# A change to a kernel

A Trainium2 kernel in raw Bass. Each change is traced through the code before it is run; then its result is given, and at the end why.

## The inputs

From the reference program:

~~~python
D_MODEL = 1024
BATCH = 1
SEQ = 512
DEPTH = 2
DEC_BATCH = 1
DEC_SEQ = 32
PAST_LEN = 256
CHUNK = 64
HEAD_DIM = 64
N_HEADS_A = 8
N_HEADS_B = 8
WIDTH_A = N_HEADS_A * HEAD_DIM
WIDTH_B = N_HEADS_B * HEAD_DIM
MIX_WIDTH = WIDTH_A + WIDTH_B
IDX_HEADS = 8
IDX_DIM = 64
TOPK_MAX = 256
Q_BLOCK = 128
N_BUCKETS = 32
T5_MAX_DISTANCE = 128
D_FF = 2816
CONV_WIDTH = 3
EPS = 1e-6
PROJ_SPLITS = (WIDTH_A, WIDTH_A, WIDTH_A, WIDTH_B, WIDTH_B, WIDTH_B, IDX_HEADS * IDX_DIM, IDX_DIM, IDX_HEADS)
PROJ_WIDTH = 3 * WIDTH_A + 3 * WIDTH_B + IDX_HEADS * IDX_DIM + IDX_DIM + IDX_HEADS
kernel_name = "hybrid_stickbreaking_dsa_convffn_step"
_drawn_inputs = setup_inputs
def setup_inputs(seed: int = 0) -> dict:
    key = jax.random.key(seed)
    ks = jax.random.split(key, 20)
    f32 = jnp.float32
    nrm = lambda k, shape, s=1.0: jax.random.normal(k, shape, f32) * s
    return {
        "x_prompt": nrm(ks[0], (BATCH, SEQ, D_MODEL)),
        "x_sample": nrm(ks[1], (DEC_BATCH, DEC_SEQ, D_MODEL)),
        "cache_a_k": nrm(ks[2], (DEPTH, DEC_BATCH, PAST_LEN, N_HEADS_A, HEAD_DIM)),
        "cache_a_v": nrm(ks[3], (DEPTH, DEC_BATCH, PAST_LEN, N_HEADS_A, HEAD_DIM)),
        "cache_b_k": nrm(ks[4], (DEPTH, DEC_BATCH, PAST_LEN, N_HEADS_B, HEAD_DIM)),
        "cache_b_v": nrm(ks[5], (DEPTH, DEC_BATCH, PAST_LEN, N_HEADS_B, HEAD_DIM)),
        "cache_idx_k": nrm(ks[6], (DEPTH, DEC_BATCH, PAST_LEN, IDX_DIM)),
        "state_ffn_conv": nrm(ks[7], (DEPTH, DEC_BATCH, CONV_WIDTH - 1, 2 * D_FF)),
        "rel_bias": nrm(ks[8], (N_BUCKETS, N_HEADS_B), 0.5),
        "norm1": 1.0 + nrm(ks[9], (DEPTH, D_MODEL), 0.01),
        "w_in": nrm(ks[10], (DEPTH, D_MODEL, PROJ_WIDTH), D_MODEL ** -0.5),
        "q_norm": 1.0 + nrm(ks[11], (DEPTH, HEAD_DIM), 0.01),
        "k_norm": 1.0 + nrm(ks[12], (DEPTH, HEAD_DIM), 0.01),
        "w_out": nrm(ks[13], (DEPTH, MIX_WIDTH, D_MODEL), MIX_WIDTH ** -0.5),
        "norm2": 1.0 + nrm(ks[14], (DEPTH, D_MODEL), 0.01),
        "w_up": nrm(ks[15], (DEPTH, D_MODEL, 2 * D_FF), D_MODEL ** -0.5),
        "conv_w": nrm(ks[16], (DEPTH, CONV_WIDTH, 2 * D_FF), CONV_WIDTH ** -0.5),
        "conv_b": nrm(ks[17], (DEPTH, 2 * D_FF), 0.01),
        "w_down": nrm(ks[18], (DEPTH, D_FF, D_MODEL), D_FF ** -0.5),
    }
def setup_inputs(seed=0):
    import zlib
    import numpy as np
    out = dict(_drawn_inputs(seed))
    spreads = {}
    factors = {'q_norm': 8.0, 'k_norm': 6.074, 'norm2': 3.924, 'conv_b': 4.445}
    for name, (base, spread) in spreads.items():
        noise = np.random.default_rng([zlib.crc32(name.encode()), seed]).standard_normal(out[name].shape)
        drawn = base * np.exp(spread * noise) if base else spread * noise
        out[name] = __import__('jax').numpy.asarray(drawn.astype(out[name].dtype))
    for name, factor in factors.items():
        out[name] = (out[name] * factor).astype(out[name].dtype)
    return out
~~~

## The kernel

This version passes the check below. Parts that the changes do not touch are left out, as marked.

~~~python
from contextlib import ExitStack
import math
import numpy as np
import concourse.bass as bass
from concourse import mybir
F32 = mybir.dt.float32
F32R = mybir.dt.float32r
BF16 = mybir.dt.bfloat16
ALU = mybir.AluOpType
ACT = mybir.ActivationFunctionType
P = 128
DM, SEQ, DEPTH, DEC, PAST = 1024, 512, 2, 32, 256
CHUNK, HD, NH, IDX_HEADS = 64, 64, 8, 8
DFF = 2816
EPS = 1e-6
N_BUCKETS, T5_MAX = 32, 128
TOK = SEQ + DEC
HALF = TOK // 2
KT = DM // P
PAIRS = NH // 2
QB = SEQ // P
KS = PAST + DEC
SKB = 3
TOPK_P = min(256, SEQ // 4)
TOPK_S = min(256, (PAST + DEC) // 4)
FT = DFF // P
PARTS = [8, 8, FT - 16]
UFT = 2 * FT
BIG = float(2.0 ** 100)
OUTSIDE = -3.0e38
TAKEN = -3.35e38
TAKEN_MAX = -3.2e38
EARLY = 3
AHEAD = KT - 2
X_CHUNKS = 4
LINE = 640
REL0 = 511
ZCAP = 40.0
COLS = [SEQ - c * P for c in range(QB)]
WOFF = [sum((b + 1) * P for b in range(c)) for c in range(QB + 1)]
def t5_bucket_of(rel):
    half, exact = N_BUCKETS // 2, N_BUCKETS // 4
    base = half if rel > 0 else 0
    n = abs(rel)
    if n < exact:
        return base + n
    large = exact + int(np.float32(np.log(np.float32(n / exact)) / np.float32(math.log(T5_MAX / exact)))
                        * np.float32(half - exact))
    return base + min(large, half - 1)
def constants():
    k, q = np.arange(P)[:, None], np.arange(P)[None, :]
    ident = (k == q)
    f = np.stack([ident, np.ones((P, P)), (k // HD == q // HD), (k + q == P - 1)]).astype(np.float32)
    neg = np.stack([-(k >= q).astype(np.float32), -np.ones((P, P))]).astype(np.float32)
    rep = (k % DEC == q % DEC) & (k < DEC)
    b = np.stack([ident, np.where(k >= q, -BIG, 0.0), rep]).astype(np.float32)
    hot = np.zeros((N_BUCKETS, LINE), np.float32)
    for r in range(LINE):
        hot[t5_bucket_of(r - REL0), r] = 1.0
    return f, neg, b, hot
class Events:
    def __init__(self, sem, keys, by=1):
        by_layer = keys if isinstance(keys, dict) else {l: keys for l in range(DEPTH)}
        self.sem = sem
        self.nth = {}
        for l in range(DEPTH):
            for k in by_layer[l]:
                assert (l, k) not in self.nth
                self.nth[(l, k)] = (len(self.nth) + 1) * by
        self.total = len(self.nth) * by
    def at(self, layer, key):
        return self.nth[(layer, key)]
    def last(self, layer, key):
        return self.nth[(layer - 1, key)]
def product(kind, i):
    return [("G", kind, i, 0), ("G", kind, i, 1)]
B_TILES = [(2 * p + e, b) for p in range(PAIRS) for b in range(QB) for e in range(2)] + [("s", 0), ("s", 1)]
def a_phase():
    fill = [("aq", 1), ("ak", 1), ("aq", 2), ("ak", 2), ("aq", 3), ("ak", 3), ("bv", 0), ("bv", 1), ("bv", 2)]
    halves = [half for u in fill for half in product(*u)]
    turn, leave = [("T", "av", PAIRS - 1), ("T", "ak", 0)], []
    def take():
        half = halves.pop(0)
        if half[3] == 1:
            leave.append(("E", *half[1:3]))
        return [half]
    def left():
        unit = leave.pop(0)
        if unit[1] in ("ak", "bv"):
            turn.append(("T", *unit[1:]))
        return [unit]
    def turned():
        return [turn.pop(0)] if turn else []
    s = []
    for h in range(NH - 2):
        s += [("AZ", h), ("AP", h)] + ([("AW", h // 2 - 1)] if h % 2 == 0 and h else []) + take() + take() + left() + [("TOPK", 1 + h % 2), ("AS", h)]
        s += (turned() if h % 2 == 0 else []) + [("AX", h)] + (turned() if h % 2 == 0 else [])
        s += take() + (left() if h % 2 else [])
        if h == NH - 3:
            s += turned()
    assert not halves and not leave
    bq, bk, bq1 = product("bq", 0), product("bk", 0), product("bq", 1)
    s += [("AZ", 6), ("AP", 6), ("AW", 2)] + turn + [bq[0], bq[1], ("E", "bq", 0), ("S", "bq", 0), ("AS", 6), ("AX", 6)]
    s += [("N", "bq", 0), ("Y", "bq", 0), bk[0], ("M", "bq", 0), ("W", "bq", 0), ("AZ", 7), ("AP", 7), bk[1], bq1[0]]
    s += [("E", "bk", 0), ("S", "bk", 0), ("TOPK", 1), ("AS", 7), ("AX", 7), ("N", "bk", 0), ("Y", "bk", 0), ("TOPK", 1)]
    s += [("ASZ",), ("AW", 3), bq1[1], ("ASP",), ("E", "bq", 1), ("ASS",), ("M", "bk", 0), ("W", "bk", 0), ("S", "bq", 1), product("bk", 1)[0], ("ASV",)]
    return s
def b_phase():
    n = len(B_TILES) // 2
    first, half, after = ({j: [] for j in range(n + 1)} for _ in range(3))
    for q in range(PAIRS - 1):
        p, j = q + 1, QB * q
        k = product("bk", p)
        first[j] += [("N", "bq", p), ("BR", j), ("Y", "bq", p), ("M", "bq", p)]
        half[j] += [k[0]] if q else []
        after[j] += [("W", "bq", p)]
        first[j + 1] += [("BR", j + 1)]
        half[j + 1] += [k[1], ("E", "bk", p)]
        after[j + 1] += [("S", "bk", p)]
        first[j + 2] += [("N", "bk", p), ("BR", j + 2), ("Y", "bk", p), ("M", "bk", p)]
        first[j + 3] += [("T", "bk", p - 1), ("BR", j + 3), ("W", "bk", p)]
        if p < PAIRS - 1:
            later = product("bq", p + 1)
            half[j + 2] += [later[0]]
            half[j + 3] += [later[1], ("E", "bq", p + 1)]
            after[j + 3] += [("S", "bq", p + 1)]
    last = QB * (PAIRS - 1)
    value = product("bv", PAIRS - 1)
    half[last - 1] += [value[0]]
    half[last] += [value[1], ("E", "bv", PAIRS - 1)]
    first[last] += [("T", "bk", PAIRS - 1)]
    first[last + 1] += [("T", "bv", PAIRS - 1)]
    half[last + 1] += [("G", "wo", 0, 0)]
    half[last + 3] += [("G", "wo", 1, 0)]
    for j in range(last, n):
        first[j] += [("BR", j)]
    for j in range(9):
        after[j] += [("TOPK", 1)]
    for j in range(KT // 2):
        after[9 + j // 2] += [("O", j)]
    s = []
    for j in range(n + 1):
        if j < n:
            s += [("BL", j), ("BX", 2 * j), ("BX", 2 * j + 1)]
        s += first[j] + half[j]
        if j >= 2 and B_TILES[2 * j - 4][1] == QB - 1:
            s += [("BV", (j - 2) // QB)]
        if j:
            s += [("BT", 2 * j - 2), ("BT", 2 * j - 1)]
        s += after[j]
    s += [("BV", "s")]
    return s
def layer_steps(l):
    halves = product("ik", 0)
    norm = [("R", 1), ("Y", "R", 1), ("M", "R", 1), ("E", "ik", 0)]
    s = [("LK", "i"), halves[0], halves[1], ("LG",)]
    s += product("iq", 0) + norm if l == 0 else norm + product("iq", 0)
    s += [("E", "iq", 0)] + product("iq", 1) + [("E", "iq", 1), ("kci",), ("LK", "a"), ("T", "ik", 0), ("IDX", 0, 0)]
    for p, unit in enumerate((("iq", 2), ("iq", 3), ("av", 0))):
        halves = product(*unit)
        s += [halves[0], ("IDX", p, 1), halves[1], ("E", *unit), ("IDX", p + 1, 0)]
    halves = product("av", 1)
    s += [("kc", "a"), ("LK", "b"), halves[0], ("IDX", PAIRS - 1, 1), halves[1]]
    flips = [[("flip", i) for i in range(a, b)] if l == 0 else [] for a, b in ((0, 4), (4, 8), (8, 10))]
    s += [("T", "av", 0), ("E", "av", 1), ("TOPK", 1)] + flips[0]
    s += product("av", 2) + [("T", "av", 1), ("E", "av", 2), ("kc", "b"), ("LK", "p"), ("TOPK", 1)] + flips[1]
    s += product("aq", 0) + flips[2] + [("T", "av", 2), ("E", "aq", 0), ("TOPK", 1)] + product("ak", 0) + [("E", "ak", 0), ("TOPK", 1)]
    s += product("av", 3) + [("E", "av", 3), ("par",), ("TOPK", 1)]
    s += a_phase()
    s += b_phase()
    s += [("O", j) for j in range(KT // 2, KT)]
    s += [("G", "wo", 0, 1), ("E", "wo", 0), ("X", 2, 0), ("G", "wo", 1, 1), ("E", "wo", 1), ("X", 2, 1)]
    for m in range(2, KT):
        s += product("wo", m) + [("E", "wo", m), ("X", 2, m)]
    f = 0
    for part, n in enumerate(PARTS):
        for j in range(n):
            if f + j == 0:
                s += product("ua", 0) + [("R", 2), ("Y", "R", 2), ("M", "R", 2), ("E", "ua", 0)]
            elif j:
                s += product("ua", f + j) + [("E", "ua", f + j)]
            s += product("ug", f + j) + [("E", "ug", f + j)]
            if j < n - 1:
                s += [("F", f + j)]
        f += n
        last = part == len(PARTS) - 1
        if not last:
            s += product("ua", f) + [("F", f - 1), ("E", "ua", f)]
        else:
            s += [("F", f - 1)]
        down = [product("wd", part * KT + m) for m in range(KT)]
        if last:
            down[0:2] = [[down[0][0], down[1][0], down[0][1]], [down[1][1]]]
        for m in range(KT):
            s += down[m]
            if last and l == DEPTH - 1 and m:
                s += [("YT", m - 1)]
            s += [("E", "wd", part * KT + m)]
            if last and m < AHEAD:
                s += [("X", 1, m)] if l < DEPTH - 1 else []
            if last and m == 2:
                s += [("tail",)]
    return s
# ... lines 204 to 214 left out
        for st in body:
# ... lines 216 to 225 left out
def ring_before(i, n, slots, total=None):
    if i >= slots:
        return True, i - slots
    return False, max(j for j in range(n) if j % slots == i % slots)
def trunk(nc, io, out):
    units, steps = schedule()
    NU = len(units)
    unit_no = {u: n for n, u in enumerate(units)}
    RAW, SPLIT = 2, 2
    def of_layers(wanted, name=lambda st: st):
        return {l: [name(st) for at, st in steps if at == l and wanted(st)] for l in range(DEPTH)}
# ... lines 237 to 257 left out
    with ctx:
        def sb(name, shape, dt=F32):
            return ctx.enter_context(nc.sbuf_tensor(name, shape, dt))
        def sem(name):
            return ctx.enter_context(nc.semaphore(name))
# ... lines 263 to 265 left out
        with ExitStack() as early:
            def eb(name, shape, dt=F32):
                return early.enter_context(nc.sbuf_tensor(name, shape, dt))
# ... lines 269 to 271 left out
        with ExitStack() as pro:
            x_nat = pro.enter_context(nc.sbuf_tensor("x_nat", [P, QB, DM], F32))
            xs_nat = pro.enter_context(nc.sbuf_tensor("xs_nat", [DEC, DM], F32))
# ... lines 275 to 281 left out
        q_t = sb("q_t", [P, 2, TOK])
        k_t = sb("k_t", [P, 2, TOK])
        ik_t = sb("ik_t", [P, TOK])
        iks_t = sb("iks_t", [P, KS])
        q_smp = sb("q_smp", [P, PAIRS, 2, DEC])
        ks_t = {"a": sb("ksa_t", [P, PAIRS, KS]), "b": sb("ksb_t", [P, PAIRS, KS])}
        vs_nat = {"a": sb("vsa", [P, SKB, NH * HD]), "b": sb("vsb", [P, SKB, NH * HD])}
        cache = sb("cache", [P, 2, NH * HD])
        excl = sb("excl", [P, WOFF[QB]], BF16)
        excl_s = sb("excl_s", [DEC, KS], BF16)
# ... lines 292 to 298 left out
        with ExitStack() as same:
            work = same.enter_context(nc.sbuf_tensor("work", [P, WOFF[QB]], F32))
# ... lines 301 to 322 left out
        U = TOK + 4
# ... lines 324 to 328 left out
        g_ps = [ctx.enter_context(nc.psum_tensor(f"g_ps{i}", [P, 2, 512], F32)) for i in range(2)]
        a_pair = [ctx.enter_context(nc.psum_tensor(f"a_ps{i}", [P, 2, 512], F32)) for i in range(2)]
        a_ps = [a_pair[i // 2][:, i % 2, :] for i in range(4)]
        slots = g_ps + a_pair
        def gslot(l, key):
            return slots[slot_of[(l, key)]]
        line_dram = nc.dram_tensor("bias_line", (NH, LINE), F32, kind="Internal").ap()
        def ev(name, keys, by=1):
            return Events(sem(name), keys, by)
        def loaded_at(n):
            return 16 * (n // RAW + 1)
# ... lines 340 to 359 left out
        r_done = ev("r_done", norms)
# ... lines 361 to 363 left out
        v_out = ev("v_out", ["a", "b"], 48)
        ikdup = ev("ikdup", ["i"], 32)
        kc_done = ev("kc_done", ["i", "a", "b"])
        IB = QB + 1
        itiles = [(p, b, e) for p in range(PAIRS) for b in range(1, IB) for e in range(2)]
        def score_of(b):
            if b == QB:
                return score[0:DEC, WOFF[QB] - P:]
            return score[:, WOFF[b] - P:WOFF[b + 1] - P]
# ... lines 373 to 384 left out
        a_sp = ev("a_sp", [(h, j) for h in heads for j in (1, 2, 0)] + [("s", 0), ("s", 1)])
        as_full = ev("as_full", heads + ["s"])
        a_w = ev("a_w", heads + ["s"])
        o_full = ev("o_full", [("a", p) for p in range(PAIRS)] + [("a", "s")] + [("b", p) for p in range(PAIRS)] + [("b", "s")])
        o_out = ev("o_out", [("a", p) for p in range(PAIRS)] + [("a", "s")] + [("b", p) for p in range(PAIRS)] + [("b", "s")])
        btiles = B_TILES
        bl_full = ev("bl_full", btiles)
        b_max = ev("b_max", btiles)
        b_exp = ev("b_exp", btiles)
# ... lines 394 to 396 left out
        bt_out = ev("bt_out", btiles)
# ... lines 398 to 421 left out
        def gview(l, key, parts=P):
            return gslot(l, key)[0:parts, :, 0:HALF]
        def halves(ap):
            return ap.rearrange("p (a b) -> p a b", a=2)
        def unit_shape(n):
            kind, i = units[n]
            if kind == "ik":
                return KT, HD + IDX_HEADS
            if kind == "wd":
                return PARTS[i // KT], P
            return KT, P
        def unit_source(l, n):
# ... lines 434 to 444 left out
            else:
                W = NH * HD
# ... lines 447 to 452 left out
        def q_slot(kind, p):
            return q_use.index((kind, p)) % 2
        def k_slot(kind, p):
            return k_use.index((kind, p)) % 2
        def rows_source(kind, p):
            if kind in ("av", "bv"):
                return (nraw, vb)[p % 2][:]
            return k_t[:, k_slot(kind, p), :]
        def z_view(c):
            bank, off = [(0, 0), (1, 0), (2, 0), (1, COLS[1])][c]
            return a_ps[bank][:, off:off + COLS[c]]
        def w_view(t, c):
            off = [0, 512, 1024, 512 + COLS[1]][c]
            return t[:, off:off + COLS[c]]
        ZB = [(0, 512), (512, 512), (1024, 256)]
        SPLIT_W = [512, COLS[1], 256]
        sp_hi = act_hi[:, PAIRS:KT, :].rearrange("p a b -> p (a b)")
        def relu_of(i):
            return prob[:, i % 4, :]
        def a_wts(h, j):
            o, w = ZB[j]
            if h % 2 == 0:
                return wts[:, o:o + w]
            return prob[:, j, 0:w]
        def bt_bank(i):
            t = btiles[i]
            if t[0] != "s" and t[1] < 2:
                return a_ps[2][:, (i % 2) * 256:(i % 2) * 256 + 256]
            return a_ps[2 + i % 2]
        def pair_weights(w, e, c):
            if w == "b":
                return w_view((wts, work)[e], c)
            bank, off = [(0, 0), (1, 0), (2, 0), (1, COLS[1])][c]
            return a_wts(e, bank)[:, off:off + COLS[c]]
        def prob_f(j):
            return prob[:].rearrange("p a b -> p (a b)")[:, 0:TOK] if j % 2 == 0 else nraw[:]
        def norm_raw(kind):
            return nraw[:] if kind == "bq" else o_t[:, KT - 1, :]
        sq_keys = [st for l, st in steps if st[0] == "S" and l == 0]
        def sq_slot(key):
            return sq[:, sq_keys.index(key) % 2, :]
        def turn_ps(i):
            return a_ps[i % 4]
        def x_high(act, which, j):
            act.activation(prob_f(j), x_t[:, j, :], ACT.Copy, scale=gains[:, which - 1, j:j + 1])
            act.drain()
            act.activation(h_hi[:, j, :], prob_f(j), ACT.Copy).then_inc(xg_done.sem, 1)
        def squares(dve, j):
            part, total = sq[:, 0, :], sq[:, 1, :]
            if j == 0:
                dve.tensor_tensor(total, x_t[:, 0, :], x_t[:, 0, :], ALU.mult)
            else:
                dve.tensor_tensor(part, x_t[:, j, :], x_t[:, j, :], ALU.mult)
                dve.drain()
                dve.tensor_tensor(total, total, part, ALU.add)
            dve.drain()
            if j == KT - 1:
                dve.sem_inc(sqx_done.sem, 1)
        def x_low(pool, j):
            pool.tensor_tensor(h_lo[:, j, :], prob_f(j), h_hi[:, j, :].bitcast(F32), ALU.subtract).then_inc(x_split.sem, 1)
        def freed(eng, l, key):
            eng.sem_inc(g_free[slot_of[(l, key)]].sem, 1)
        row_keys = [k for l, k in rows_out.nth if l == 0]
        def prev_rows(eng, l, kind, p):
            i = row_keys.index((kind, p) if kind != "ik" else ("ik",))
            if i:
                eng.wait_ge(rows_out.sem, rows_out.at(l, row_keys[i - 1]))
            else:
                if l:
                    eng.wait_ge(tail_out.sem, tail_out.last(l, "t"))
        def idx_blocks(half):
            return (range(1, 3), range(3, IB))[half]
        def idx_shape(b):
            return (b * P, (b + 1) * P, P) if b < QB else (SEQ, KS, DEC)
        def b_width(t):
            return KS if t[0] == "s" else (t[1] + 1) * P
        o_keys = [k for l, k in o_full.nth if l == 0]
        def o_high(j):
            return act_lo[:, (j + KT // 2) % KT, :]
        def f_place(f):
            part = 0
            while f >= PARTS[part]:
                f -= PARTS[part]
                part += 1
            return part, f
        def v_product(pe, l, w, p):
            if w == "b" or p == 0:
                pe.wait_ge(t_done.sem, t_done.at(l, ("T", w + "v", p if w == "b" else PAIRS - 1)))
            key = o_keys[o_keys.index((w, p)) - 1]
            if o_keys.index((w, p)):
                pe.wait_ge(o_out.sem, o_out.at(l, key))
            for c in range(QB):
                for e in range(2):
                    d = slice(e * HD, (e + 1) * HD)
                    mm = pe.matmul(a_ps[3][d, c * P:SEQ], v_nat[:, c, p * P + e * HD:p * P + (e + 1) * HD], pair_weights(w, e, c),
                                   start=(c == 0), stop=(c == QB - 1), skip_group_check=True)
            mm.then_inc(o_full.sem, 1)
        def user_done(eng, l, kind, p):
            def w(e, key):
                eng.wait_ge(e.sem, e.at(l, key))
# ... lines 553 to 564 left out
        def q_free(eng, l, kind, p):
            same, m = ring_before(q_use.index((kind, p)), len(q_use), 2)
            if same or l:
                user_done(eng, l if same else l - 1, *q_use[m])
        def k_free(eng, l, kind, p):
            same, m = ring_before(k_use.index((kind, p)), len(k_use), 2)
            if same or l:
                user_done(eng, l if same else l - 1, *k_use[m])
        def topk_rounds(dve, l):
            prompt = [(P, score_of(b), excl[:, WOFF[b]:WOFF[b + 1]]) for b in range(1, QB)]
            sample = [(DEC, score_of(QB), excl_s[:])]
            if l:
                dve.wait_ge(bl_full.sem, bl_full.last(l, ("s", 1)))
            for b in range(1, QB):
                dve.memset(score_of(b)[0:CHUNK, b * P + CHUNK:(b + 1) * P], OUTSIDE)
            dve.drain()
# ... lines 581 to 595 left out
        def o_evac(dve, l, w, h):
            dve.wait_ge(o_full.sem, o_full.at(l, (w, h)))
            if (w, h) == ("a", 0):
                if l:
# ... lines 600 to 612 left out
        def _(sp):
# ... lines 614 to 624 left out
            for l, st in steps:
# ... lines 626 to 649 left out
                elif k == "LG":
                    sp.wait_ge(xg_done.sem, xg_done.at(l, ("X", 1, KT - 1)))
                    if l:
                        sp.wait_ge(r_done.sem, r_done.last(l, ("bk", PAIRS - 1)))
                    sp.dma_start(gains[:], io["gains"][l]).then_inc(gains_in.sem, 16)
                    sp.dma_start(qk_gain[:], io["qk_gain"][l]).then_inc(gains_in.sem, 16)
                elif k == "LK":
# ... lines 657 to 671 left out
                    src = io["cache_a_k" if w == "a" else "cache_b_k"][l][0].rearrange("(t p) h d -> p t (h d)", p=P)
                    sp.dma_start(cache[:], src).then_inc(cache_in[w].sem, 16)
                    if l:
                        sp.wait_ge(o_out.sem, o_out.last(l, (w, "s")))
                    src = io["cache_a_v" if w == "a" else "cache_b_v"][l][0].rearrange("(t p) h d -> p t (h d)", p=P)
                    sp.dma_start(vs_nat[w][:, 0:2, :], src).then_inc(vcache_in[w].sem, 16)
                elif k == "E" and st[1] == "ik":
                    sp.wait_ge(e_done.sem, e_done.at(l, st))
                    sp.dma_start(ik_t[HD:P, :], ik_t[0:HD, :]).then_inc(ikdup.sem, 16)
                    sp.dma_start(iks_t[HD:P, PAST:KS], ik_t[0:HD, SEQ:TOK]).then_inc(ikdup.sem, 16)
                elif k == "T":
                    sp.wait_ge(t_done.sem, t_done.at(l, st))
# ... lines 684 to 691 left out
                    elif p == PAIRS - 1:
                        for t in range(2):
                            sp.dma_start(out["p_" + kind][l].rearrange("(t p) d -> p t d", p=P)[:, 2 * t:2 * t + 2, :], v_nat[:, 2 * t:2 * t + 2, :]).then_inc(v_out.sem, 16)
                        sp.dma_start(out["s_" + kind][l], vs_nat[kind[0]][0:DEC, 2, :]).then_inc(v_out.sem, 16)
                elif k == "tail":
                    sp.wait_ge(tail_nat_done.sem, tail_nat_done.at(l, "t"))
# ... lines 698 to 704 left out
        def _(act):
# ... lines 706 to 711 left out
            for l, st in steps:
# ... lines 713 to 721 left out
                elif k == "X":
# ... lines 723 to 731 left out
                    else:
                        act.wait_ge(gains_in.sem, gains_in.at(l, "g"))
                        act.wait_ge(x_new.sem, x_new.at(l, ("wo", j)))
                        act.wait_ge(g_full.sem, g_full.at(l, ("G", "bk", PAIRS - 1)))
                    if i >= 2:
                        act.wait_ge(x_split.sem, x_split.at(*x_order[i - 2]))
# ... lines 738 to 753 left out
                elif k == "T":
# ... lines 755 to 757 left out
                    if kind in ("av", "bv"):
                        cols = slice(p * P, (p + 1) * P)
                        if p == 0 and kind == "av":
                            if l:
                                act.wait_ge(g_full.sem, g_full.last(l, ("G", "wd", 3 * KT - 1)))
                            if l:
                                act.wait_ge(v_out.sem, v_out.last(l, "b"))
                        if kind == "bv":
                            act.wait_ge(o_full.sem, o_full.at(l, ("a", p)))
                            act.wait_ge(v_out.sem, v_out.at(l, "a"))
                        act.activation(v_nat[:, :, cols], g[:, 0, :].rearrange("p (t c) -> p t c", t=QB), ACT.Copy)
                        if p == 0:
                            if l:
                                act.wait_ge(o_full.sem, o_full.last(l, (kind[0], "s")))
                        ins = act.activation(vs_nat[kind[0]][0:DEC, 2, cols], g[0:DEC, 1, 0:P], ACT.Copy)
                        act.drain()
                        freed(act, l, st)
# ... lines 775 to 815 left out
                elif k == "AX":
                    h = st[1]
                    act.wait_ge(as_full.sem, as_full.at(l, h))
                    if h >= 2:
                        act.wait_ge(o_full.sem, o_full.at(l, ("a", h // 2 - 1)))
                    elif h == 0 and l:
                        act.wait_ge(o_full.sem, o_full.last(l, ("b", "s")))
                        act.wait_ge(a_prod.sem, a_prod.last(l, FT - 1))
                    for j, (o, w) in enumerate(ZB):
                        ins = act.activation(a_wts(h, j), a_ps[j][:, 0:w], ACT.Exp)
# ... lines 826 to 832 left out
                elif k == "ASS":
                    act.wait_ge(as_full.sem, as_full.at(l, "s"))
                    act.wait_ge(o_full.sem, o_full.at(l, ("a", PAIRS - 1)))
                    act.activation(wts[:, 0:512], a_ps[0][:, 0:512], ACT.Exp)
                    act.activation(wts[0:DEC, 512:768], a_ps[1][0:DEC, 0:256], ACT.Exp).then_inc(a_w.sem, 1)
# ... lines 838 to 843 left out
                elif k == "BT":
# ... lines 845 to 848 left out
                    if t[0] == "s":
                        act.activation(wts[:, t[1] * 384:t[1] * 384 + 256], src[:, 0:256], ACT.Copy)
                        act.activation(wts[0:DEC, t[1] * 384 + 256:t[1] * 384 + 384], src[0:DEC, 256:384], ACT.Copy).then_inc(bt_out.sem, 1)
                    else:
                        b = t[1]
                        n = min(b + 1, QB - 1)
                        dest = (wts, work)[t[0] % 2]
                        dst = dest[:].rearrange("p (c q) -> p c q", q=P)[:, b:b + 3 * (n - 1) + 1:3, :]
                        ins = act.activation(dst, src[:, 0:n * P].rearrange("p (c q) -> p c q", q=P), ACT.Copy)
                        if b == QB - 1:
                            ins = act.activation(w_view(dest, b), src[:, b * P:(b + 1) * P], ACT.Copy)
                        ins.then_inc(bt_out.sem, 1)
                elif k == "O":
                    j = st[1]
                    act.wait_ge(o_out.sem, o_out.at(l, ("a" if j < PAIRS else "b", "s")))
                    if j == 0:
                        act.wait_ge(tk_done.sem, tk_done.at(l, "s"))
                    if j == PAIRS:
                        act.wait_ge(v_out.sem, v_out.at(l, "b"))
                    act.activation(o_high(j), o_t[:, j, :], ACT.Copy).then_inc(o_hi.sem, 1)
                elif k == "E" and st[1] in ("ua", "ug"):
                    kind, f = st[1], st[2]
                    act.wait_ge(e_done.sem, e_done.at(l, st))
                    if f:
                        act.wait_ge(a_prod.sem, a_prod.at(l, f - 1))
                    else:
                        act.wait_ge(o_full.sem, o_full.at(l, ("b", "s")))
                    if (kind, f) == ("ua", 0):
                        act.activation(u_both[:, :, SEQ + 2:SEQ + 4], state_in[:, 0], ACT.Copy)
                        act.drain()
# ... lines 879 to 924 left out
        def _(pe):
# ... lines 926 to 938 left out
            for l, st in steps:
                k = st[0]
                if st[:3] in used:
                    g = gslot(l, st[:3])
                    if not (k == "G" and st[3] == 1):
# ... lines 944 to 947 left out
                        if slot == 2 and first:
                            pe.wait_ge(v_done.sem, v_done.at(l, ("R", 2)))
                        elif slot == 3 and first:
                            pe.wait_ge(o_out.sem, o_out.at(l, ("b", "s")))
                            pe.wait_ge(bt_out.sem, bt_out.at(l, ("s", 1)))
                        elif slot == 3 and turn == 0:
                            pe.wait_ge(pro_free, KT)
                        elif turn:
                            pe.wait_ge(g_free[slot].sem, g_free[slot].at(*mine[turn - 1]))
                if k == "G":
# ... lines 958 to 963 left out
                    for j in range(st[3] * kt // 2, (st[3] + 1) * kt // 2):
# ... lines 965 to 969 left out
                        if kind == "wd":
                            xh, xl = act_hi[:, j, :], act_lo[:, j, :]
                            if i % KT == 0:
                                pe.wait_ge(a_lo.sem, a_lo.at(l, sum(PARTS[:i // KT]) + j))
                        if kind == "wo":
                            xh, xl = o_high(j), act_hi[:, j, :]
# ... lines 976 to 1019 left out
                elif k == "T":
                    kind, p = st[1], st[2]
                    if kind == "bk":
                        pe.wait_ge(r_done.sem, r_done.at(l, ("bk", p)))
                    else:
                        pe.wait_ge(e_done.sem, e_done.at(l, ("E", kind, p)))
                    c = HD + IDX_HEADS if kind == "ik" else P
                    src = rows_source(kind, p)[0:c]
                    for t in range(QB):
                        pe.transpose(g[:, 0, t * P:t * P + c], src[:, t * P:(t + 1) * P], ident[0:c, 0:c])
                    pe.transpose(g[0:DEC, 1, 0:c], src[:, SEQ:TOK], ident[0:c, 0:c]).then_inc(g_full.sem, 1)
                elif k == "tail":
                    pe.wait_ge(a_hi.sem, a_hi.at(l, FT - 1))
# ... lines 1033 to 1035 left out
                elif k == "IDX":
                    p = st[1]
                    pe.wait_ge(e_done.sem, e_done.at(l, ("E", "iq", p)))
                    if st[1:] == (0, 0):
                        pe.wait_ge(ikdup.sem, ikdup.at(l, "i"))
                        pe.wait_ge(kc_done.sem, kc_done.at(l, "i"))
                        if l:
                            pe.wait_ge(o_out.sem, o_out.last(l, ("b", "s")))
                        pe.wait_ge(v_done.sem, v_done.at(l, ("R", 1)))
                        if l:
                            pe.wait_ge(g_free[3].sem, g_free[3].last(l, slot_last[(3, l - 1)]))
# ... lines 1047 to 1106 left out
                elif k == "YT":
                    m = st[1]
                    pe.wait_ge(x_new.sem, x_new.at(l, ("wd", 2 * KT + m)))
                    for t in range(QB):
                        pe.transpose(g[:, 0, t * P:(t + 1) * P], x_t[:, m, t * P:(t + 1) * P], ident)
                    pe.transpose(g[0:DEC, 1, 0:P], x_t[:, m, SEQ:TOK], ident).then_inc(g_full.sem, 1)
                elif k == "AW":
                    p = st[1]
                    pe.wait_ge(a_w.sem, a_w.at(l, 2 * p + 1))
                    v_product(pe, l, "a", p)
                elif k in ("ASZ", "ASS", "ASV"):
# ... lines 1118 to 1139 left out
                    else:
                        pe.wait_ge(a_w.sem, a_w.at(l, "s"))
                        pe.wait_ge(o_out.sem, o_out.at(l, ("a", PAIRS - 1)))
                        for p in range(PAIRS):
                            for kb in range(SKB):
                                r, o = (P, kb * 256) if kb < 2 else (DEC, 512)
                                mm = pe.matmul(a_ps[3][:, p * 64:(p + 1) * 64], vs_nat["a"][0:r, kb, p * P:(p + 1) * P], wts[0:r, o + p * 64:o + (p + 1) * 64],
                                               start=(kb == 0), stop=(kb == SKB - 1))
                        mm.then_inc(o_full.sem, 1)
                elif k == "BL":
                    j = st[1]
# ... lines 1151 to 1157 left out
                    if (0, 1) in pair:
                        pe.wait_ge(tk_done.sem, tk_done.at(l, "p"))
                    if pair[0][0] == "s":
                        pe.wait_ge(kc_done.sem, kc_done.at(l, "b"))
                        pe.wait_ge(tk_done.sem, tk_done.at(l, "s"))
                        for half in range(2):
                            z = a_ps[half][:, 0:w]
                            for r in range(2):
                                p = 2 * half + r
                                pe.matmul(z[r * 64:(r + 1) * 64, :], q_smp[:, p, :, :], ks_t["b"][:, p, :], start=True, stop=False, skip_group_check=True)
                            pe.matmul(z, rep_b[0:DEC, :], excl_s[:], start=False, stop=True, skip_group_check=True).then_inc(bl_full.sem, 1)
                    else:
                        p = pair[0][0] // 2
                        if b == 0:
                            pe.wait_ge(r_done.sem, r_done.at(l, ("bk", p)))
                        for e in range(2):
                            r = slice(e * HD, (e + 1) * HD)
                            pe.matmul(a_ps[e][:, 0:w], q_t[r, q_slot("bq", p), b * P:(b + 1) * P], k_t[r, k_slot("bk", p), 0:w], start=True, stop=False)
                        for e in range(2):
                            pe.matmul(a_ps[e][:, 0:w], ident_b, excl[:, WOFF[b]:WOFF[b] + w], start=False, stop=True).then_inc(bl_full.sem, 1)
                elif k == "BT":
                    i = st[1]
                    if i % 2 == 0 and i:
                        pe.wait_ge(bt_out.sem, bt_out.at(l, btiles[i - 1]))
                    if i % 2 and btiles[i][1] == 2:
                        p = btiles[i][0] // 2
                        pe.wait_ge(o_out.sem, o_out.at(l, ("b", p - 1) if p else ("a", "s")))
                    if btiles[i] == ("s", 1):
                        pe.wait_ge(o_out.sem, o_out.at(l, ("b", PAIRS - 1)))
                    pe.wait_ge(b_nrm.sem, b_nrm.at(l, btiles[i]))
                    w = b_width(btiles[i])
                    to = bt_bank(i)
# ... lines 1190 to 1193 left out
                elif k == "BV":
                    if st[1] != "s":
                        pe.wait_ge(bt_out.sem, bt_out.at(l, (2 * st[1] + 1, QB - 1)))
                        v_product(pe, l, "b", st[1])
                    else:
                        pe.wait_ge(bt_out.sem, bt_out.at(l, ("s", 1)))
                        pe.wait_ge(vcache_in["b"].sem, vcache_in["b"].at(l, "v"))
                        pe.wait_ge(o_out.sem, o_out.at(l, ("b", PAIRS - 1)))
                        for p in range(PAIRS):
                            for kb in range(SKB):
                                r = P if kb < 2 else DEC
                                o = (p // 2) * 384 + kb * P + (p % 2) * 64
                                mm = pe.matmul(a_ps[3][:, p * 64:(p + 1) * 64], vs_nat["b"][0:r, kb, p * P:(p + 1) * P], wts[0:r, o:o + 64],
                                               start=(kb == 0), stop=(kb == SKB - 1))
                        mm.then_inc(o_full.sem, 1)
        @block.vector
        def _(dve):
# ... lines 1211 to 1221 left out
            for l, st in steps:
# ... lines 1223 to 1230 left out
                elif k == "kc":
                    dve.wait_ge(g_full.sem, g_full.at(l, st))
                    if l:
                        dve.wait_ge(o_full.sem, o_full.last(l, (st[1], "s")))
                    g = gslot(l, st)
                    for a in range(2):
                        dve.tensor_copy(ks_t[st[1]][:, 2 * a:2 * a + 2, 0:PAST], g[:, a, :].rearrange("p (b k) -> p b k", b=2))
# ... lines 1238 to 1260 left out
                elif k == "X":
                    if st == ("X", 2, 0):
                        dve.wait_ge(g_full.sem, g_full.at(l, ("N", "bk", PAIRS - 1)))
                    if st[1] == 1 and l == 0:
                        j = st[2]
# ... lines 1266 to 1289 left out
                elif k == "W":
                    kind, p = st[1], st[2]
                    if kind == "bq":
# ... lines 1293 to 1295 left out
                        if p == 1:
                            dve.wait_ge(o_full.sem, o_full.at(l, ("a", "s")))
                        for pair in (range(2) if p == 1 else [p] if p else []):
                            for e in range(2):
# ... lines 1300 to 1303 left out
                        dve.scalar_tensor_tensor(k_t[:, k_slot("bk", p), :], norm_raw("bk"), qk_gain[:, 1:2], vb[:], ALU.mult, ALU.mult)
# ... lines 1305 to 1308 left out
                elif k == "E":
# ... lines 1310 to 1312 left out
                    if kind in ("iq", "aq"):
                        q_free(dve, l, kind, p)
                        dve.scalar_tensor_tensor(halves(q_t[:, q_slot(kind, p), :]), g, HD ** -0.5, halves(rstd[:]), ALU.mult, ALU.mult)
                        if kind == "aq":
                            dve.drain()
                            if p == 0:
                                if l:
                                    dve.wait_ge(o_full.sem, o_full.last(l, ("b", "s")))
                            for e in range(2):
                                r = slice(e * HD, (e + 1) * HD)
                                dve.tensor_copy(q_smp[r, p, e, :], q_t[r, q_slot(kind, p), SEQ:TOK])
                    elif kind in ("ik", "av", "bv", "ak"):
                        if kind in ("ik", "ak"):
# ... lines 1326 to 1352 left out
                    else:
                        col = p if kind == "ua" else FT + p
                        u = ubuf[kind]
                        if p == 0:
                            dve.wait_ge(r_done.sem, r_done.at(l, ("R", 2)))
                            dve.wait_ge(bt_out.sem, bt_out.at(l, ("s", 1)))
                            dve.memset(u[:, 0:2], 0.0)
                        for a in range(2):
                            lo = a * HALF
                            segs = [(lo, min(lo + HALF, SEQ), 2)] if a == 0 else [(lo, SEQ, 2), (SEQ, TOK, 4)]
                            for s0, s1, sh in segs:
                                dve.tensor_tensor(u[:, s0 + sh:s1 + sh], g[:, a, s0 - lo:s1 - lo], rstd[:, s0:s1], ALU.mult)
# ... lines 1365 to 1445 left out
                elif k == "BL":
                    for i in (2 * st[1], 2 * st[1] + 1):
                        t = btiles[i]
                        w = b_width(t)
                        dve.wait_ge(bl_full.sem, bl_full.at(l, t))
                        if i >= 4:
                            dve.wait_ge(bt_full.sem, bt_full.at(l, btiles[i - 4]))
# ... lines 1453 to 1495 left out
_OUT = [("y_p", (1, SEQ, DM)), ("y_s", (1, DEC, DM)),
# ... lines 1497 to 1502 left out
def kernel(**inputs):
# ... lines 1504 to 1506 left out
    data = {k: np.ascontiguousarray(v) for k, v in inputs.items()}
# ... lines 1508 to 1515 left out
    for name, a in data.items():
        arrays["in_" + name] = a
        io[name] = nc.dram_tensor("in_" + name, a.shape, mybir.dt.from_np(a.dtype), kind="ExternalInput").ap()
    out = {}
    for name, shape in _OUT:
        ap = nc.dram_tensor("out_" + name, shape, F32, kind="ExternalOutput").ap()
# ... lines 1522 to 1532 left out
~~~

## The check

Each version is built for the chip and then run in the instruction-level simulator with its race detector on. The run must end, and the outputs must be finite and agree with the reference within bounds. A version can fail by a data race, a semaphore race, a deadlock, NaN or inf, wrong values, a read of memory that it has not written, or a refusal by the build. The simulator fills memory that was never written with NaN and refuses most reads of bytes that still belong to an earlier tile.

## Change 1, to the kernel above

~~~diff
--- before.py
+++ after.py
@@ -74,7 +74,10 @@
         return self.nth[(layer - 1, key)]
 def product(kind, i):
     return [("G", kind, i, 0), ("G", kind, i, 1)]
-B_TILES = [(2 * p + e, b) for p in range(PAIRS) for b in range(QB) for e in range(2)] + [("s", 0), ("s", 1)]
+B_PAIRS = [[(2 * p + e, b) for b in range(QB) for e in range(2)] for p in range(PAIRS)]
+B_TILES = sum(B_PAIRS[:-1], []) + [("s", 0), ("s", 1)] + B_PAIRS[-1]
+B_LAST = B_TILES[-1]
+B_ORDER = [0, 1, 2, "s", 3]
 def a_phase():
     fill = [("aq", 1), ("ak", 1), ("aq", 2), ("ak", 2), ("aq", 3), ("ak", 3), ("bv", 0), ("bv", 1), ("bv", 2)]
     halves = [half for u in fill for half in product(*u)]
@@ -138,17 +141,22 @@
         after[j] += [("TOPK", 1)]
     for j in range(KT // 2):
         after[9 + j // 2] += [("O", j)]
+    for p in range(PAIRS - 1):
+        after[14 + p] += [("O", PAIRS + p)]
     s = []
     for j in range(n + 1):
         if j < n:
             s += [("BL", j), ("BX", 2 * j), ("BX", 2 * j + 1)]
         s += first[j] + half[j]
-        if j >= 2 and B_TILES[2 * j - 4][1] == QB - 1:
-            s += [("BV", (j - 2) // QB)]
+        done = B_TILES[2 * j - 4] if j >= 2 else (0, 0)
+        if done[0] == "s":
+            s += [("BV", "s")]
+        elif done[1] == QB - 1:
+            s += [("BV", done[0] // 2)]
         if j:
             s += [("BT", 2 * j - 2), ("BT", 2 * j - 1)]
         s += after[j]
-    s += [("BV", "s")]
+    s += [("BV", PAIRS - 1), ("O", KT - 1)]
     return s
 def layer_steps(l):
     halves = product("ik", 0)
@@ -168,7 +176,6 @@
     s += product("av", 3) + [("E", "av", 3), ("par",), ("TOPK", 1)]
     s += a_phase()
     s += b_phase()
-    s += [("O", j) for j in range(KT // 2, KT)]
     s += [("G", "wo", 0, 1), ("E", "wo", 0), ("X", 2, 0), ("G", "wo", 1, 1), ("E", "wo", 1), ("X", 2, 1)]
     for m in range(2, KT):
         s += product("wo", m) + [("E", "wo", m), ("X", 2, m)]
@@ -284,7 +291,11 @@
         ik_t = sb("ik_t", [P, TOK])
         iks_t = sb("iks_t", [P, KS])
         q_smp = sb("q_smp", [P, PAIRS, 2, DEC])
+        with ExitStack() as same:
+            o_high_k = same.enter_context(nc.sbuf_tensor("o_high_k", [P, 2, TOK], F32R))
         ks_t = {"a": sb("ksa_t", [P, PAIRS, KS]), "b": sb("ksb_t", [P, PAIRS, KS])}
+        with ExitStack() as same:
+            o_high_a = same.enter_context(nc.sbuf_tensor("o_high_a", [P, 2, TOK], F32R))
         vs_nat = {"a": sb("vsa", [P, SKB, NH * HD]), "b": sb("vsb", [P, SKB, NH * HD])}
         cache = sb("cache", [P, 2, NH * HD])
         excl = sb("excl", [P, WOFF[QB]], BF16)
@@ -385,8 +396,8 @@
         a_sp = ev("a_sp", [(h, j) for h in heads for j in (1, 2, 0)] + [("s", 0), ("s", 1)])
         as_full = ev("as_full", heads + ["s"])
         a_w = ev("a_w", heads + ["s"])
-        o_full = ev("o_full", [("a", p) for p in range(PAIRS)] + [("a", "s")] + [("b", p) for p in range(PAIRS)] + [("b", "s")])
-        o_out = ev("o_out", [("a", p) for p in range(PAIRS)] + [("a", "s")] + [("b", p) for p in range(PAIRS)] + [("b", "s")])
+        o_full = ev("o_full", [("a", p) for p in range(PAIRS)] + [("a", "s")] + [("b", p) for p in B_ORDER])
+        o_out = ev("o_out", [("a", p) for p in range(PAIRS)] + [("a", "s")] + [("b", p) for p in B_ORDER])
         btiles = B_TILES
         bl_full = ev("bl_full", btiles)
         b_max = ev("b_max", btiles)
@@ -528,6 +539,8 @@
             return KS if t[0] == "s" else (t[1] + 1) * P
         o_keys = [k for l, k in o_full.nth if l == 0]
         def o_high(j):
+            if j >= PAIRS:
+                return (o_high_a, o_high_k)[(j - PAIRS) // 2][:, j % 2, :]
             return act_lo[:, (j + KT // 2) % KT, :]
         def f_place(f):
             part = 0
@@ -574,7 +587,7 @@
             prompt = [(P, score_of(b), excl[:, WOFF[b]:WOFF[b + 1]]) for b in range(1, QB)]
             sample = [(DEC, score_of(QB), excl_s[:])]
             if l:
-                dve.wait_ge(bl_full.sem, bl_full.last(l, ("s", 1)))
+                dve.wait_ge(bl_full.sem, bl_full.last(l, B_LAST))
             for b in range(1, QB):
                 dve.memset(score_of(b)[0:CHUNK, b * P + CHUNK:(b + 1) * P], OUTSIDE)
             dve.drain()
@@ -672,7 +685,7 @@
                     src = io["cache_a_k" if w == "a" else "cache_b_k"][l][0].rearrange("(t p) h d -> p t (h d)", p=P)
                     sp.dma_start(cache[:], src).then_inc(cache_in[w].sem, 16)
                     if l:
-                        sp.wait_ge(o_out.sem, o_out.last(l, (w, "s")))
+                        sp.wait_ge(o_out.sem, o_out.last(l, ("b", PAIRS - 1)))
                     src = io["cache_a_v" if w == "a" else "cache_b_v"][l][0].rearrange("(t p) h d -> p t (h d)", p=P)
                     sp.dma_start(vs_nat[w][:, 0:2, :], src).then_inc(vcache_in[w].sem, 16)
                 elif k == "E" and st[1] == "ik":
@@ -768,7 +781,7 @@
                         act.activation(v_nat[:, :, cols], g[:, 0, :].rearrange("p (t c) -> p t c", t=QB), ACT.Copy)
                         if p == 0:
                             if l:
-                                act.wait_ge(o_full.sem, o_full.last(l, (kind[0], "s")))
+                                act.wait_ge(o_full.sem, o_full.last(l, ("b", PAIRS - 1)))
                         ins = act.activation(vs_nat[kind[0]][0:DEC, 2, cols], g[0:DEC, 1, 0:P], ACT.Copy)
                         act.drain()
                         freed(act, l, st)
@@ -819,7 +832,7 @@
                     if h >= 2:
                         act.wait_ge(o_full.sem, o_full.at(l, ("a", h // 2 - 1)))
                     elif h == 0 and l:
-                        act.wait_ge(o_full.sem, o_full.last(l, ("b", "s")))
+                        act.wait_ge(o_full.sem, o_full.last(l, ("b", PAIRS - 1)))
                         act.wait_ge(a_prod.sem, a_prod.last(l, FT - 1))
                     for j, (o, w) in enumerate(ZB):
                         ins = act.activation(a_wts(h, j), a_ps[j][:, 0:w], ACT.Exp)
@@ -851,6 +864,8 @@
                         act.activation(wts[0:DEC, t[1] * 384 + 256:t[1] * 384 + 384], src[0:DEC, 256:384], ACT.Copy).then_inc(bt_out.sem, 1)
                     else:
                         b = t[1]
+                        if b == 0 and t[0] // 2 == PAIRS - 1:
+                            act.wait_ge(o_full.sem, o_full.at(l, ("b", "s")))
                         n = min(b + 1, QB - 1)
                         dest = (wts, work)[t[0] % 2]
                         dst = dest[:].rearrange("p (c q) -> p c q", q=P)[:, b:b + 3 * (n - 1) + 1:3, :]
@@ -860,11 +875,9 @@
                         ins.then_inc(bt_out.sem, 1)
                 elif k == "O":
                     j = st[1]
-                    act.wait_ge(o_out.sem, o_out.at(l, ("a" if j < PAIRS else "b", "s")))
+                    act.wait_ge(o_out.sem, o_out.at(l, ("a", "s") if j < PAIRS else ("b", PAIRS - 1 if j == KT - 1 else "s")))
                     if j == 0:
                         act.wait_ge(tk_done.sem, tk_done.at(l, "s"))
-                    if j == PAIRS:
-                        act.wait_ge(v_out.sem, v_out.at(l, "b"))
                     act.activation(o_high(j), o_t[:, j, :], ACT.Copy).then_inc(o_hi.sem, 1)
                 elif k == "E" and st[1] in ("ua", "ug"):
                     kind, f = st[1], st[2]
@@ -872,7 +885,7 @@
                     if f:
                         act.wait_ge(a_prod.sem, a_prod.at(l, f - 1))
                     else:
-                        act.wait_ge(o_full.sem, o_full.at(l, ("b", "s")))
+                        act.wait_ge(o_full.sem, o_full.at(l, ("b", PAIRS - 1)))
                     if (kind, f) == ("ua", 0):
                         act.activation(u_both[:, :, SEQ + 2:SEQ + 4], state_in[:, 0], ACT.Copy)
                         act.drain()
@@ -948,8 +961,8 @@
                         if slot == 2 and first:
                             pe.wait_ge(v_done.sem, v_done.at(l, ("R", 2)))
                         elif slot == 3 and first:
-                            pe.wait_ge(o_out.sem, o_out.at(l, ("b", "s")))
-                            pe.wait_ge(bt_out.sem, bt_out.at(l, ("s", 1)))
+                            pe.wait_ge(o_out.sem, o_out.at(l, ("b", PAIRS - 1)))
+                            pe.wait_ge(bt_out.sem, bt_out.at(l, B_LAST))
                         elif slot == 3 and turn == 0:
                             pe.wait_ge(pro_free, KT)
                         elif turn:
@@ -1040,7 +1053,7 @@
                         pe.wait_ge(ikdup.sem, ikdup.at(l, "i"))
                         pe.wait_ge(kc_done.sem, kc_done.at(l, "i"))
                         if l:
-                            pe.wait_ge(o_out.sem, o_out.last(l, ("b", "s")))
+                            pe.wait_ge(o_out.sem, o_out.last(l, ("b", PAIRS - 1)))
                         pe.wait_ge(v_done.sem, v_done.at(l, ("R", 1)))
                         if l:
                             pe.wait_ge(g_free[3].sem, g_free[3].last(l, slot_last[(3, l - 1)]))
@@ -1181,9 +1194,9 @@
                         pe.wait_ge(bt_out.sem, bt_out.at(l, btiles[i - 1]))
                     if i % 2 and btiles[i][1] == 2:
                         p = btiles[i][0] // 2
-                        pe.wait_ge(o_out.sem, o_out.at(l, ("b", p - 1) if p else ("a", "s")))
+                        pe.wait_ge(o_out.sem, o_out.at(l, ("b", ("s" if p == PAIRS - 1 else p - 1)) if p else ("a", "s")))
                     if btiles[i] == ("s", 1):
-                        pe.wait_ge(o_out.sem, o_out.at(l, ("b", PAIRS - 1)))
+                        pe.wait_ge(o_out.sem, o_out.at(l, ("b", PAIRS - 2)))
                     pe.wait_ge(b_nrm.sem, b_nrm.at(l, btiles[i]))
                     w = b_width(btiles[i])
                     to = bt_bank(i)
@@ -1198,7 +1211,7 @@
                     else:
                         pe.wait_ge(bt_out.sem, bt_out.at(l, ("s", 1)))
                         pe.wait_ge(vcache_in["b"].sem, vcache_in["b"].at(l, "v"))
-                        pe.wait_ge(o_out.sem, o_out.at(l, ("b", PAIRS - 1)))
+                        pe.wait_ge(o_out.sem, o_out.at(l, ("b", PAIRS - 2)))
                         for p in range(PAIRS):
                             for kb in range(SKB):
                                 r = P if kb < 2 else DEC
@@ -1231,7 +1244,7 @@
                 elif k == "kc":
                     dve.wait_ge(g_full.sem, g_full.at(l, st))
                     if l:
-                        dve.wait_ge(o_full.sem, o_full.last(l, (st[1], "s")))
+                        dve.wait_ge(o_full.sem, o_full.last(l, ("b", PAIRS - 1)))
                     g = gslot(l, st)
                     for a in range(2):
                         dve.tensor_copy(ks_t[st[1]][:, 2 * a:2 * a + 2, 0:PAST], g[:, a, :].rearrange("p (b k) -> p b k", b=2))
@@ -1317,7 +1330,7 @@
                             dve.drain()
                             if p == 0:
                                 if l:
-                                    dve.wait_ge(o_full.sem, o_full.last(l, ("b", "s")))
+                                    dve.wait_ge(o_full.sem, o_full.last(l, ("b", PAIRS - 1)))
                             for e in range(2):
                                 r = slice(e * HD, (e + 1) * HD)
                                 dve.tensor_copy(q_smp[r, p, e, :], q_t[r, q_slot(kind, p), SEQ:TOK])
@@ -1355,7 +1368,7 @@
                         u = ubuf[kind]
                         if p == 0:
                             dve.wait_ge(r_done.sem, r_done.at(l, ("R", 2)))
-                            dve.wait_ge(bt_out.sem, bt_out.at(l, ("s", 1)))
+                            dve.wait_ge(bt_out.sem, bt_out.at(l, B_LAST))
                             dve.memset(u[:, 0:2], 0.0)
                         for a in range(2):
                             lo = a * HALF
~~~

### Trace

1. Hunks in order.
- `B_TILES`: the sample tiles move to indices 24, 25 and pair 3 to 26..33; `B_LAST = (7, 3)`; `B_ORDER` is new.
- `b_phase`: ("O",4..6) go into `after[14..16]`; "BV" is chosen from `done`; the tail becomes ("BV",3), ("O",7).
- `layer_steps`: the old ("O",4..7) are removed.
- New F32R tensors `o_high_k` and `o_high_a`, [128, 2, 544], each freed at once, before `ksa_t` and before `vsa`.
- `o_full`, `o_out`: b keys in the order 0, 1, 2, s, 3.
- `o_high(j)`: j 4, 5 in `o_high_a`; j 6, 7 in `o_high_k`.
- `topk_rounds`: `bl_full` wait on `B_LAST`.
- SP "LK", ACT "T", ACT "AX": previous-layer waits on ("b",3).
- ACT "BT": new wait on `o_full` ("b","s") for pair 3, b = 0.
- ACT "O": new `o_out` keys; the `v_out` "b" wait is removed.
- ACT "E" ua/ug, PE slot 3, PE "IDX": waits on ("b",3) or `B_LAST`.
- PE "BT" and "BV" s: `o_out` keys on `a_ps[3]`.
- DVE "kc", "E" aq, "E" ua/ug: waits on ("b",3) or `B_LAST`.

2. Which "BV" steps are emitted? `B_TILES` has 24 + 2 + 8 = 34 entries, so n = 17 and j runs over `range(18)`. `done = B_TILES[2j-4]`:
- j = 5: index 6, (0,3), ("BV",0). j = 9: index 14, ("BV",1). j = 13: index 22, (4,3), ("BV",2).
- j = 14: index 24, ("s",0), ("BV","s").
- j = 15, 16, 17: indices 26, 28, 30, that is (6,0), (6,1), (6,2); nothing.

("BV",3) follows the loop, after ("BT",32), ("BT",33) at j = 17. The order is 0, 1, 2, s, 3, once each, as `B_ORDER` counts. Layer 0 values: b0 = 6, b1 = 7, b2 = 8, bs = 9, b3 = 10, so ("b",3) is the last increment of a layer, which fits every `.last(l, ("b", PAIRS - 1))`.

3. Does the sample step at j = 12 have its operands? ("BL",12) reads `q_smp` and `ks_t["b"]` for all four p. ("W","bq",3) is in `after[8]` and ("W","bk",3) in `first[11]`, both earlier in the steps. The printed waits are `kc_done` "b" and `tk_done` "s". The wait `r_done.at(l, ("bk", p))` with p = 3 stands only in the prompt branch, which now runs at j = 13, after the sample. Indirect order: `first[11]` holds ("T","bk",2), whose `r_done` wait is on ("bk",2); ("T","bk",3) is in `first[12]`, after ("BL",12). The head of "BL" (1151 to 1157) and the writer of the `ks_t["b"]` tail are left out, so a race here is possible but not shown.

("BV","s") at j = 14 reads `vs_nat["b"][0:DEC, 2, 384:512]`, written by ACT ("T","bv",3) in `first[13]`, followed by `act.drain()`. ACT's ("BT",25) at j = 13 comes after that drain, and PE waits on `bt_out` ("s",1). This one closes.

4. Deadlock in the tail? At j = 13 PE runs ("BV",2), then ("BT",24), then ("BT",25), which waits on `o_out` ("b",2), the evacuation of the product just issued. At j = 14 PE runs ("BV","s") before ("BT",26), so ACT's new wait on `o_full` ("b","s") is met by an earlier PE step. It also keeps ACT's writes to `wts` behind the sample product's reads. ("O",4) in `after[14]` waits on `o_out` ("b","s") = 9. ("BT",31), b = 2, writes `a_ps[3]` after the same key. `v_product` for pair 3 waits on the previous key, ("b","s"). No cycle in the printed lines.

5. Sample "BT" at j = 13 writes `wts[:, 0:256]` while ("BV",2) reads `wts` through `pair_weights`. PE issues the ("BT",24) work after those matmuls. The Trainium skill, "TensorE: Matmul & The Clock Gate", states that matmuls start and end in program order, and ACT's source wait (845 to 848) is left out. Nothing printed shows a fault.

6. Where do the new tensors lie? The Trainium skill does not say how freed space is reused. The kernel's naming (`with ExitStack() as same`, as for `work`) and its allocation pattern mark the tensor as sharing bytes with the next allocation. Bytes per partition:
- `o_high_k`: 2 × 544 × 4 = 4352; `ksa_t`: 4 × 288 × 4 = 4608. It lies inside `ksa_t`.
- `o_high_a`: 4352; `vsa`: 3 × 512 × 4 = 6144. It lies inside `vsa`.

In `vsa`, block 2 begins at byte 2 × 2048 = 4096. `o_high(5)` is `o_high_a[:, 1, :]`, bytes 2176 to 4351, so it covers `vsa[:, 2, 0:64]`, bytes 4096 to 4351.

7. Who last touched `vsa` and `ksa_t` before ("O",4..7)?
- PE sample steps of phase a read both; the ACT wait on `o_out` ("b","s") = 9 lies behind ("a","s") = 5. Closed.
- The SP DMA `sp.dma_start(out["s_" + kind][l], vs_nat[kind[0]][0:DEC, 2, :]).then_inc(v_out.sem, 16)` reads block 2 for "av". ACT ("T","bv",p) waits on `v_out.at(l, "a")` = 48, all three DMAs, and lies earlier on ACT. Closed.

8. The removed wait `v_out.at(l, "b")`. It guarded ("O",4) writing `act_lo[:, 0]`, because the wait at ("T","av",0) on ("G","wd",23) suggests that `v_nat` shares bytes with `act_lo`. ("O",4..7) no longer write there. But the wait also ordered everything later on ACT behind the `v_nat` output DMAs of "bv", issued at ("T","bv",3), j = 13. The next printed wait on `v_out` "b" is at the next layer's ("T","av",0). In between, the "F" steps fill `act_lo[:, j]`, read by "wd" after `a_lo`. If `v_nat` is `act_lo[:, 0:4]`, that write meets the DMA read with no printed order. The Trainium skill, "DMA: Bandwidth & Descriptors", states that only the full semaphore count shows a DMA complete and that completion is not first-in first-out per issuing engine; whether later weight loads from SP give an order is not traced here. The aliasing and the "F" waits are left out.

9. Next-layer reuse. SP reloads `vs_nat["a"][:, 0:2, :]` after `o_out.last(l, ("b",3))`. The readers of `o_high_a` now include the "wo" matmuls, which come after that event. The SP step ("LK","a") follows ("E","ik",0), where SP waits on `e_done` of the new layer, which lies behind the PE "ik" product and so behind all earlier "wo" matmuls. DVE "kc" waits on a `g_full` of the new layer. Both close. Each `o_high(j)` half is written whole by ACT before "wo" reads it, the `o_hi` wait being left out.

10. ("G","wo",0,0) at j = 13 and ("G","wo",1,0) at j = 15 use k-tiles 0..3, whose "O" steps sit in `after[9]`, `after[10]`. The second halves follow ("O",7). The "O" order 0..7 is kept.

11. Weighing. No deadlock, count mismatch or illegal operand appears. Two orderings are lost in the printed lines: the `v_out` "b" wait before later writes to `act_lo` (step 8), and the `r_done` ("bk",3) wait that used to precede the sample logits (step 3). The second would be met first, at j = 12 of layer 0, where the DVE work of ("W","bk",3) in `first[11]` has no printed wait before PE's ("BL",12). Both depend on unseen lines, but each removes an order that the passing code had. The forecast is a data race.

Verdict before the run: it fails with a data race (chance of passing: 36 in 100).

### Result

The version read memory that it had not written, or went out of bounds.

~~~text
RuntimeError: Attempt to read data for sbuf tensor ksb_t (id: 28) accessed memory that's partially uninitialized
~~~

## Trying a fix

Step 3 names it: `ksb_t` in the message is `ks_t["b"]`, read at ("BL",12) without the `r_done` ("bk",3) wait; its unwritten part is likely the pair 3 tail. The sample branch needs that wait. Step 8's dropped `v_out` "b" order is mended too.

~~~diff
--- before.py
+++ after.py
@@ -879,4 +879,6 @@
                     if j == 0:
                         act.wait_ge(tk_done.sem, tk_done.at(l, "s"))
+                    if j == KT - 1:
+                        act.wait_ge(v_out.sem, v_out.at(l, "b"))
                     act.activation(o_high(j), o_t[:, j, :], ACT.Copy).then_inc(o_hi.sem, 1)
                 elif k == "E" and st[1] in ("ua", "ug"):
@@ -1172,4 +1174,5 @@
                         pe.wait_ge(tk_done.sem, tk_done.at(l, "p"))
                     if pair[0][0] == "s":
+                        pe.wait_ge(r_done.sem, r_done.at(l, ("bk", PAIRS - 1)))
                         pe.wait_ge(kc_done.sem, kc_done.at(l, "b"))
                         pe.wait_ge(tk_done.sem, tk_done.at(l, "s"))
~~~

("W","bk",3) stands in `first[11]`, before ("BL",12), so the new PE wait cannot close a cycle. It covers the tail if the left-out increment of `r_done` follows the tail copy with a drain between, which is likely. The `v_out` wait at ("O",7) follows the output DMAs of ("T","bv",3), and no count changes. A hidden race around the new overlays or in left-out lines remains possible, but a pass is more likely than not. Chance of passing: 77 in 100.

The patched version passed the check.

The run confirms that the build and check accept both waits; the patched version was not run on a chip. The `r_done` wait cures the unwritten read: the other added wait stands on ACT at ("O",7), later in the steps than ("BL",12). The lines that write the tail of `ks_t["b"]` and increment `r_done` are left out. The `v_out` wait takes back one removed order, guesses at left-out aliasing, may be more order than needed, and was not tested alone. It could perhaps also stand at `j == PAIRS`, its old place (not run).

## Why change 1 failed

The rule comes from the Trainium skill, "Trainium Architecture — The Big Picture": engines run in parallel and synchronize only through semaphores. In the passing kernel the sample pair was ("BL",16), and PE had already waited for pair 3 at ("BL",12) and ("T","bk",3). A chip has the same unordered read and could multiply stale keys into the sample logits (not run).

The trace in hindsight. Step 3 reached the cause: the `r_done` wait for p = 3 "now runs at j = 13, after the sample". Step 11 expected it to be met first, then wrote "The forecast is a data race" without asking whether those bytes had ever been written. The printed "kc" copy fills only `0:PAST` of `KS` = 288 columns, and the read falls in layer 0, so an early read meets unwritten memory, and the check reports that and not a data race.

Step 8's suspected fault was not shown by any run: the failing run stopped on another fault, and the patched version has a `v_out` "b" wait again, now at ("O",7). The guess that `v_nat` shares bytes with `act_lo` was never shown, and the pass settles nothing about it. The counts of steps 2 and 6 hold. Step 8's "later weight loads from SP" rests on lines left out.

To carry over. When a step moves earlier in a schedule, list the waits that its engine had passed before the old position and check that each one on which the step depends is still met, directly or through another wait. If the lost wait guards the first write of those bytes in the first layer, the check may report an unwritten-memory read in place of a data race.
